# A change to a kernel

A Trainium2 kernel in raw Bass. Each change is traced through the code before it is run; then its result is given, and at the end why.

## The inputs

From the reference program:

~~~python
D_MODEL = 1024
BATCH = 1
SEQ = 512
DEPTH = 1
DEC_BATCH = 8
DEC_SEQ = 1
PAST_LEN = 4096
PAGE_SIZE = 128
A_HEADS = 8
A_HEAD_DIM = 64
A_WIDTH = A_HEADS * A_HEAD_DIM
DECAY_RANK = 64
ICLR_RANK = 64
GATE_RANK = 128
GN_EPS = 64e-5
B_HEADS = 8
B_HEAD_DIM = 64
B_WIDTH = B_HEADS * B_HEAD_DIM
Q_BLOCK = 128
SHIFT_COLS = 3 * A_WIDTH + DECAY_RANK + ICLR_RANK + GATE_RANK
FOX_COLS = 3 * B_WIDTH + B_HEADS
GATE_COLS = 2 * D_MODEL
IN_COLS = SHIFT_COLS + FOX_COLS + GATE_COLS
A_SPLITS = [A_WIDTH, 2 * A_WIDTH, 3 * A_WIDTH, 3 * A_WIDTH + DECAY_RANK, 3 * A_WIDTH + DECAY_RANK + ICLR_RANK]
PEER_HEADS = 8
PEER_N_KEYS = 128
PEER_N_EXPERTS = PEER_N_KEYS * PEER_N_KEYS
PEER_TOPK = 16
PEER_QDIM = 256
PEER_HALF = PEER_QDIM // 2
PEER_BLOCK = 128
DN_ALPHA = (2.0 * DEPTH) ** 0.25
DN_BETA = (8.0 * DEPTH) ** -0.25
LN_EPS = 1e-5
kernel_name = 'rwkv7_fox_peer_hybrid_step'
~~~

The reference program's inputs, by name, type and shape:

~~~text
x_prompt: float32 [1, 512, 1024]
x_sample: float32 [8, 1, 1024]
cache_k: float32 [1, 320, 128, 8, 64]
cache_v: float32 [1, 320, 128, 8, 64]
cache_logf: float32 [1, 320, 128, 8]
state_wkv: float32 [1, 8, 8, 64, 64]
state_shift: float32 [1, 8, 1792]
page_table: int32 [8, 32]
c_prompt: float32 [1, 1024]
c_sample: float32 [8, 1024]
w_ada: float32 [1, 1024, 6144]
b_ada: float32 [1, 6144]
w_in: float32 [1, 1024, 5384]
mu_shift: float32 [1, 1792]
w0: float32 [1, 512]
w2_decay: float32 [1, 64, 512]
a0: float32 [1, 512]
a2_iclr: float32 [1, 64, 512]
g2_gate: float32 [1, 128, 512]
k_k: float32 [1, 512]
k_a: float32 [1, 512]
r_k: float32 [1, 8, 64]
ln_x_w: float32 [1, 512]
ln_x_b: float32 [1, 512]
b_forget: float32 [1, 8]
w_up_a: float32 [1, 512, 1024]
w_up_b: float32 [1, 512, 1024]
w_o: float32 [1, 1024, 1024]
ln1_g: float32 [1, 1024]
ln1_b: float32 [1, 1024]
peer_wq: float32 [1, 1024, 2048]
peer_keys1: float32 [1, 128, 128]
peer_keys2: float32 [1, 128, 128]
peer_u: float32 [1, 16384, 1024]
peer_v: float32 [1, 16384, 1024]
ln2_g: float32 [1, 1024]
ln2_b: float32 [1, 1024]
~~~

## The kernel

This version passes the check below. Parts that the changes do not touch are left out, as marked.

~~~python
from contextlib import ExitStack
from itertools import chain
import numpy as np
import concourse.bass as bass
from concourse import mybir
P = 128
D = 1024
KD = D // P
T = 512
NT = T // P
NS = 8
TT = T + NS
H = 8
HD = 64
W = H * HD
NC = W // P
SHIFT = 3 * W + 64 + 64 + 128
MS = SHIFT // P
QCOL, KCOL, VCOL, FCOL = SHIFT, SHIFT + W, SHIFT + 2 * W, SHIFT + 3 * W
GCOL = FCOL + H
IN_COLS = GCOL + 2 * D
PAGES = 32
PAGE = 128
POOL = 320
RING = 8
C = 64
NCH = T // C
NG = NCH // 2
LEVELS = 6
PH = 8
KEYS = 128
TOP = 16
SLOTS = PH * TOP
ALPHA = 2.0 ** 0.25
LN_EPS = 1e-5
GN_EPS = 64e-5
DECAY = float(np.exp(-0.5))
SCALE = HD ** -0.5
NEG = -1.0e30
LOW = -3.0e38
CONST = {}
# ... lines 42 to 47 left out
CONST_COLS = _at
CONST_B = CONST["causal"][0]
CONST_C = CONST["headones"][0]
PAR = {}
# ... lines 52 to 56 left out
PAR_ROWS = _at
def constants():
    c = np.zeros((P, CONST_COLS), np.float32)
    p = np.arange(P)
    def put(name, value):
        at, n = CONST[name]
        c[:value.shape[0], at:at + n] = value
# ... lines 64 to 82 left out
    return c
(LOAD, PROJ, SAMPLE, FOX, PRE, STATE, CHAIN, MIX, OUT, QUERY, PEER) = range(11)
def place_buffers(buffers, limit):
    best = None
# ... lines 87 to 101 left out
        if top <= limit:
            return placed
        best = min(best or top, top)
    raise AssertionError((best, limit))
BUFFERS = [
    ("const", CONST_B, LOAD, PEER), ("const_b", CONST_C - CONST_B, LOAD, FOX),
    ("const_c", CONST_COLS - CONST_C, PRE, MIX), ("par", PAR_ROWS + 24, LOAD, MIX), ("c_t", KD * 9, LOAD, PRE),
    ("stats", 16, LOAD, PEER), ("eps", 2, LOAD, PEER),
    ("x_rows", NT * D, LOAD, LOAD), ("xs_rows", D, LOAD, LOAD), ("c_rows", 2 * D, LOAD, LOAD),
    ("par_rows", P, LOAD, LOAD), ("shift_rows", SHIFT, LOAD, LOAD), ("shift_t", MS * NS, LOAD, PROJ),
    ("logf_rows", 2 * D, LOAD, LOAD), ("prefix", 2 * D, LOAD, LOAD), ("page_tot", 64, LOAD, LOAD),
    ("ada_t", 16 * 9, LOAD, PROJ), ("ada_rows", 2 * 512, LOAD, LOAD), ("h_t", KD * TT, LOAD, MIX), ("w_f", KD * H, LOAD, PROJ),
    ("wring0", 4096, LOAD, QUERY), ("wring1", 4096, LOAD, QUERY),
    ("mix", MS * TT, PROJ, MIX), ("prev", MS * TT, PROJ, PROJ), ("z9", MS * 9, PROJ, PROJ),
    ("shift_out", 512, PROJ, SAMPLE),
    ("q_t", NC * T, PROJ, FOX), ("k_t", NC * T, PROJ, FOX), ("v_rows", NT * W, PROJ, FOX),
    ("k_rows", W, PROJ, SAMPLE), ("f", TT, PROJ, FOX), ("f2", TT, PROJ, FOX), ("logf_out", NT * H, PROJ, SAMPLE),
    ("qs", W, PROJ, SAMPLE), ("ks", W, PROJ, SAMPLE), ("vs", W, PROJ, CHAIN), ("bf", 16, LOAD, PROJ),
    ("qb", NS * W, PROJ, SAMPLE), ("pages", RING * W, PROJ, CHAIN), ("scores", H * 256, PROJ, CHAIN),
    ("bias", H * 256, LOAD, SAMPLE), ("small", 585, SAMPLE, SAMPLE), ("pn_rows", NS * H, SAMPLE, CHAIN),
    ("probs", 2 * T, FOX, FOX), ("probs_t", 2 * T, FOX, FOX), ("rowstat", 3 * NT * H, FOX, FOX),
    ("b_out", NC * TT, FOX, MIX),
    ("lora", 512 * 2, LOAD, PRE),
    ("bk", NC * NCH * P, PRE, CHAIN), ("rk", NC * NCH * P, PRE, CHAIN), ("kk", NC * TT, PRE, PRE),
    ("sig", NC * TT, PRE, PRE), ("iclr", NC * TT, PRE, PRE), ("t1", NC * TT, PRE, PRE),
    ("svec", 6 * NC * NS, PRE, STATE), ("snat", 6 * W, STATE, STATE), ("shead", 6 * HD, STATE, STATE),
    ("wkv", 2048, STATE, STATE), ("wkv_tmp", 2048, STATE, STATE), ("gate", NC * TT, PRE, MIX), ("lam", NC * NCH, PRE, CHAIN),
    ("so_rows", W, STATE, MIX), ("vm", 2 * W, CHAIN, CHAIN),
    ("g", 2 * H * P, CHAIN, CHAIN), ("bkn", 2 * NC * P, CHAIN, CHAIN), ("uv", 3 * W, CHAIN, CHAIN),
    ("inv", 2 * NC * C, CHAIN, CHAIN), ("inv_t", 2 * NC * C, CHAIN, CHAIN), ("y", 2 * NC * C, CHAIN, CHAIN),
    ("xt", 2 * NC * C, CHAIN, CHAIN), ("r_sb", NC * C, CHAIN, CHAIN), ("state", NC * C, CHAIN, CHAIN),
    ("o_t", NC * TT, CHAIN, MIX),
    ("n1", NC * TT, MIX, MIX), ("n2", NC * TT, MIX, MIX), ("mixed", KD * TT, MIX, OUT), ("sg", 2 * TT, MIX, MIX),
    ("sgs", KD * NS, MIX, MIX),
    ("x2", NT * D, OUT, OUT), ("xs2", D, OUT, OUT), ("an", 4 * D, MIX, OUT), ("bc", 3 * D, MIX, OUT), ("g2", D, MIX, PEER),
    ("bb", 4 * D, MIX, MIX), ("an_rows", 2 * 512, PRE, PRE),
    ("ln1", 2 * D, OUT, OUT), ("ln2", 2 * D, OUT, PEER), ("x1", 5 * D, OUT, PEER), ("h2", 5 * D, OUT, PEER), ("g2s", D, OUT, PEER),
    ("h2_t", KD * TT, OUT, QUERY), ("key_t", 2 * P, OUT, PEER), ("key_rows", 2 * P, OUT, OUT),
    ("qp", 16 * TT, QUERY, PEER), ("ta", 2048, QUERY, PEER), ("tb", 2048, QUERY, PEER),
    ("idx", 5 * SLOTS, QUERY, PEER), ("coef", 5 * SLOTS, QUERY, PEER), ("top", 1536, QUERY, PEER),
    ("rows", RING * D, QUERY, PEER), ("spread", 32 * P, PEER, PEER), ("idx_t", 2 * P, PEER, PEER),
    ("ids_row", NS * PAGES, LOAD, CHAIN), ("ids_col", 2, LOAD, LOAD), ("svalue", 32, STATE, STATE),
    ("so_col", 32, STATE, STATE), ("idx_f", 2 * SLOTS, QUERY, PEER), ("idx_s", NS, PEER, PEER),
    ("coef_s", NS * NS, PEER, PEER), ("gelu", 448, QUERY, PEER),
]
def psum_jobs():
    jobs = []
    def ring(*names):
        jobs.extend((n, None) for n in names)
    def fixed(bank, name):
        jobs.append((name, bank))
    ring("c_t", "ada0", "par", "ada1", "adat0", "ada2", "adat1", "ada3", "adat2", "adat3")
    ring(*[f"x{t}_{u}" for t in range(NT) for u in range(2)], "xs", "shift_t", "suffix", *[f"bias{u}" for u in range(4)])
    ring("qs", *[f"q{c}" for c in range(NC)], *[f"qb{b}" for b in range(NS)])
# ... lines 156 to 169 left out
    ring(*[f"{x}{c}" for x in ("dec", "iclr", "gate") for c in range(NC)])
    ring(*[f"norm{c}" for c in range(NC)], "norm_s", *[f"an{j}" for j in range(8)])
    ring(*[f"bonus{c}" for c in range(NC)], "bonus_s")
    ring(*[f"svec{i}" for i in range(6)], "so")
# ... lines 174 to 218 left out
    for name, bank in jobs:
# ... lines 220 to 224 left out
def gathers():
    order = [("u", 0, x) for x in range(SLOTS)]
    for t in range(NT - 1):
        for x in range(SLOTS):
            order += [("u", t + 1, x), ("v", t, x)]
    for x in range(SLOTS):
        order.append(("v", NT - 1, x))
        if x == 63:
            order += [("us", NT, b) for b in range(NS)]
        if x == 111:
            order += [("vs", NT, b) for b in range(NS)]
    return order
def token(x):
    return P // 4 * (x % 4) + x // 4
def hybrid_step(nc, x_prompt, x_sample, cache_k, cache_v, cache_logf, state_wkv, state_shift, page_table,
# ... lines 240 to 247 left out
    ALU = mybir.AluOpType
    ACT = mybir.ActivationFunctionType
    AX = mybir.AxisListType
    OFF = bass.IndirectOffsetOnAxis
    ds = bass.ds
    JOB = psum_jobs()
    GATHERS = gathers()
    PLACE_IN_RING = {what: i for i, what in enumerate(GATHERS)}
    limit = (nc.sbuf_usable_end - nc.sbuf_base - 64) // 4
    PLACE = place_buffers(BUFFERS, limit)
    ctx = ExitStack()
    with ctx:
        ctx.enter_context(nc.allow_non_contiguous_dma(reason="a page's index a partition"))
        arena = ctx.enter_context(nc.sbuf_tensor("arena", [P, limit], F32))
        bank_of = [ctx.enter_context(nc.psum_tensor(f"bank{i}", [P, 512], F32)) for i in range(8)]
        def sem(name):
            return ctx.enter_context(nc.semaphore(name))
        def buf(name):
            at, n, _, _ = PLACE[name]
            return arena[:, at:at + n]
        def const(name):
            at, n = CONST[name]
            part, base = ("const", 0) if at < CONST_B else ("const_b", CONST_B) if at < CONST_C else ("const_c", CONST_C)
            return buf(part)[:, at - base:at - base + n]
# ... lines 272 to 275 left out
        par = buf("par")[:, 0:PAR_ROWS]
        par_more = buf("par")[:, PAR_ROWS:PAR_ROWS + 24]
        one_minus_mu, one_minus_ka = par_more[:, 0:MS], par_more[:, MS:MS + NC]
        def param(name, a=0, b=None):
            at, n = PAR[name]
            return par[:, at + a:at + (n if b is None else b)]
        def blocks(name, n):
            return buf(name).rearrange("p (n x) -> p n x", n=n)
        h_t = blocks("h_t", KD)
        c_t = blocks("c_t", KD)
        ada_t = blocks("ada_t", 16)
# ... lines 287 to 295 left out
        def sm(a, b):
            return buf("small")[:, a:b]
# ... lines 298 to 310 left out
        an, bc, g2, ln1, ln2 = buf("an"), blocks("bc", 3), buf("g2"), blocks("ln1", 2), blocks("ln2", 2)
# ... lines 312 to 344 left out
        an_in = sem("an_in")
        mod_out = [sem("mod_out0"), sem("mod_out1")]
        key_in = sem("key_in")
        x2_in = sem("x2_in")
# ... lines 349 to 357 left out
        state_ready = sem("state_ready")
        a_ready = sem("a_ready")
        dev_squares = sem("dev_squares")
        h2_ready = sem("h2_ready")
        top_s_ready = sem("top_s_ready")
        coef_s_ready = sem("coef_s_ready")
        c_sigmoid = sem("c_sigmoid")
        f_abs = sem("f_abs")
        f_log = sem("f_log")
        shifted = sem("shifted")
        exps_ready = sem("exps_ready")
        norm_ready = sem("norm_ready")
        pre_acts = sem("pre_acts")
# ... lines 371 to 384 left out
        OUTPUTS = [0]
        def gathered_row(what):
            return gathered[:, PLACE_IN_RING[what] % RING, :]
        def wait_row(e, what):
            turn, j = divmod(PLACE_IN_RING[what], RING)
            e.wait_ge(row_in[j], 16 * (turn + 1))
        def wait_used(e, what):
            turn, j = divmod(PLACE_IN_RING[what], RING)
            e.wait_ge(row_free[j], turn + 1)
        def release(ins, what):
            ins.then_inc(row_free[PLACE_IN_RING[what] % RING], 1)
        wada = w_ada.rearrange("l (k p) n -> (l p) k n", p=P)
        win = w_in.rearrange("l (k p) n -> (l p) k n", p=P)
        WEIGHTS = [(f"ada{j}", [(wada[:, :, 512 * j:512 * (j + 1)], 0, 512)]) for j in range(4)]
        WEIGHTS += [("q", [(win[:, :, QCOL:QCOL + W], 0, 512)]), ("k", [(win[:, :, KCOL:KCOL + W], 0, 512)]),
                    ("v", [(win[:, :, VCOL:VCOL + W], 0, 512)])]
        WEIGHTS += [(f"z{j}", [(win[:, :, 512 * j:min(512 * (j + 1), SHIFT)], 0, min(512, SHIFT - 512 * j))])
                    for j in range(4)]
        WEIGHTS += [(f"an{j}", [(wada[:, :, 2 * D + 512 * j:2 * D + 512 * (j + 1)], 0, 512)]) for j in range(8)]
        for br, up in (("A", w_up_a), ("B", w_up_b)):
            wup = up.rearrange("l (k p) n -> (l p) k n", p=P)
# ... lines 406 to 412 left out
        WJOB = {name: i for i, (name, _) in enumerate(WEIGHTS)}
        def arrivals(i):
            return 16 * sum(len(parts) for j, (_, parts) in enumerate(WEIGHTS[:i + 1]) if j % 2 == i % 2)
        def slot(i, at, k, n):
            return wring[i % 2][:, at:at + k * n].rearrange("p (k n) -> p k n", k=k)
        def full(e, job):
            bank, n = JOB[job]
            e.wait_ge(bank_full[bank], n + 1)
        def read(e, job):
            bank, n = JOB[job]
            e.wait_ge(bank_free[bank], n + 1)
        def bank(job):
            return bank_of[JOB[job][0]]
        def make_link(e, step):
            count = [0]
            def link(ins, job=None, signal=None, at=None):
                if job is not None:
                    ins.then_inc(bank_free[JOB[job][0]], 1)
                    e.wait_ge(bank_free[JOB[job][0]], JOB[job][1] + 1)
                elif signal is not None:
                    ins.then_inc(signal, 1)
                    e.wait_ge(signal, at)
                else:
                    count[0] += 1
                    ins.then_inc(step, 1)
                    e.wait_ge(step, count[0])
            def tick(ins):
                count[0] += 1
                ins.then_inc(step, 1)
                return count[0]
            link.tick = tick
            return link
        def end_phase(e, phase):
            e.drain().then_inc(phase_end, 1)
            e.wait_ge(phase_end, 3 * (phase + 1))
        def col(name, n, i=0):
            return buf(name)[:, i:i + n]
# ... lines 450 to 456 left out
        def _(sp):
            def load(dst, src, signal):
                sp.dma_start(dst, src).then_inc(signal, 16)
            def store(dst, src):
                sp.dma_start(dst, src).then_inc(stored, 16)
                OUTPUTS[0] += 16
            def weights(*names):
                for name in names:
                    i = WJOB[name]
                    if i >= 2:
                        full(sp, last_use[WEIGHTS[i - 2][0]])
                    for src, at, n in WEIGHTS[i][1]:
                        load(slot(i, at, src.shape[1], n), src, w_in_slot[i % 2])
# ... lines 470 to 474 left out
            weights("ada0")
            load(buf("const_b"), consts[:, CONST_B:CONST_C], masks_in)
            for name, src in (("mu_shift", mu_shift), ("w0", w0), ("a0", a0), ("k_k", k_k), ("k_a", k_a),
                              ("r_k", r_k.rearrange("l h n -> l (h n)")), ("ln_x_w", ln_x_w), ("ln_x_b", ln_x_b),
# ... lines 479 to 486 left out
            load(buf("bf")[0:8, 8:16], b_forget.to_broadcast([8, H]), forget_in)
            load(buf("w_f").rearrange("p (k n) -> p k n", k=KD), win[:, :, FCOL:FCOL + H], wf_in)
            load(buf("lora")[0:64, 0:512], w2_decay.rearrange("l r n -> (l r) n"), lora_in)
            load(buf("lora")[64:128, 0:512], a2_iclr.rearrange("l r n -> (l r) n"), lora_in)
# ... lines 491 to 513 left out
            sp.wait_ge(stored, OUTPUTS[0])
            sp.sem_inc(proj_stored, 1)
            sp.wait_ge(phase_end, 3 * (FOX + 1))
            load(buf("const_c"), consts[:, CONST_C:CONST_COLS], masks_in)
            for j in range(8):
                read(sp, f"an{j}")
                load(scratch_m[:, 512 * j:512 * (j + 1)], buf("an_rows")[0:9, 512 * (j % 2):512 * (j % 2 + 1)], mod_out[j % 2])
                weights(f"an{j + 2}" if j < 6 else f"A{j - 6}")
            sp.wait_ge(phase_end, 3 * (PRE + 1))
            load(buf("wkv"), state_wkv.rearrange("l b h (e i) j -> (l b h e) (i j)", e=2), state_in)
            for i in range(6):
                read(sp, f"svec{i}")
            load(scratch.rearrange("k b w -> b k w"), buf("snat")[0:8, :].rearrange("b (k w) -> b k w", k=6), heads_out)
# ... lines 527 to 539 left out
            read(sp, "state")
            store(new_wkv_prompt.rearrange("l o h i j -> i (l o h) j"),
                  buf("y")[0:64, 0:512].rearrange("i (h j) -> i h j", h=H))
            sp.wait_ge(stored, OUTPUTS[0])
            sp.sem_inc(wkv_stored, 1)
            sp.wait_ge(phase_end, 3 * (CHAIN + 1))
            sp.wait_ge(mod_out[0], 4 * 16)
            sp.wait_ge(mod_out[1], 4 * 16)
            load(buf("bb"), b_ada[:, 2 * D:6 * D].to_broadcast([P, 4 * D]), an_in)
            load(buf("bc"), scratch_m[8:9, 0:3 * D].to_broadcast([P, 3 * D]), an_in)
            load(g2, scratch_m[8:9, 3 * D:4 * D].to_broadcast([P, D]), an_in)
            load(buf("an")[0:8, :], scratch_m[0:8, :], an_in)
            weights("A2", "A3", "B0", "B1", "B2", "B3", "wo0", "wo1")
            sp.wait_ge(phase_end, 3 * (MIX + 1))
            load(buf("key_rows")[:, 0:P], peer_keys1.rearrange("l n c -> (l n) c"), key_in)
            load(buf("key_rows")[:, P:2 * P], peer_keys2.rearrange("l n c -> (l n) c"), key_in)
# ... lines 556 to 568 left out
        def _(pool):
            pool.wait_ge(ids_in, 32)
            pages_logf = cache_logf.rearrange("l n s h -> (l n) (s h)")
            for t in range(2):
                nc.gpsimd.indirect_dma_start(buf("logf_rows")[:, t * D:(t + 1) * D], None, pages_logf[:, :],
                                             OFF(ap=buf("ids_col")[:, t:t + 1].bitcast(U32), axis=0)).then_inc(logf_in, 16)
            pool.wait_ge(phase_end, 3 * (LOAD + 1))
            ids = buf("ids_row")[0:1, :].bitcast(I32)
            for past, cache in enumerate((cache_k, cache_v)):
# ... lines 578 to 603 left out
        def _(pe):
            mm = nc.tensor.matmul
            def begin(job):
                b, n = JOB[job]
                if n:
                    pe.wait_ge(bank_free[b], n)
                return bank_of[b]
            def end(ins, job):
                ins.then_inc(bank_full[JOB[job][0]], 1)
            def weight(name, k, n, at=0):
                i = WJOB[name]
                pe.wait_ge(w_in_slot[i % 2], arrivals(i))
                return slot(i, at, k, n)
            def product_of(out, pairs, **more):
                for i, (a, b) in enumerate(pairs):
                    ins = mm(out, a, b, start=i == 0, stop=i == len(pairs) - 1, **more)
                return ins
            def turn(out, in_):
                n = in_.shape[0]
                at = in_.start_partition if isinstance(in_.start_partition, int) else in_.start_partition()
                return nc.tensor.transpose(out, in_, ident[at:at + n, at:at + n])
            pe.wait_ge(consts_in, 16)
            pe.wait_ge(silu_ready, 1)
            o = begin("c_t")
            for k in range(KD):
                ins = turn(o[:, 9 * k:9 * k + 9], buf("c_rows")[0:9, P * k:P * (k + 1)])
            end(ins, "c_t")
            read(pe, "c_t")
            def turn_ada(j):
                read(pe, f"ada{j}")
                o = begin(f"adat{j}")
                for m in range(4):
                    ins = turn(o[:, 9 * m:9 * m + 9], buf("ada_rows")[0:9, 512 * (j % 2) + P * m:512 * (j % 2) + P * (m + 1)])
                end(ins, f"adat{j}")
            for j in range(4):
                w = weight(f"ada{j}", KD, 512)
                end(product_of(begin(f"ada{j}")[0:9, :], [(c_t[:, k, :], w[:, k, :]) for k in range(KD)]), f"ada{j}")
                if j:
                    turn_ada(j - 1)
                else:
                    pe.wait_ge(par_in, 16 * len(PAR))
                    end(turn(begin("par")[:, 0:PAR_ROWS], buf("par_rows")[0:PAR_ROWS, :]), "par")
            turn_ada(3)
            pe.wait_ge(x_in, 32)
# ... lines 648 to 664 left out
            pe.wait_ge(prefix_ready, 1)
            end(product_of(begin("suffix")[:, 0:16], [(const("suffix"), buf("page_tot")[:, 0:16])]), "suffix")
            pe.wait_ge(tot_ready, 1)
            for u in range(4):
# ... lines 669 to 672 left out
                end(ins, f"bias{u}")
            end_phase(pe, LOAD)
            hs = [h_t[:, k, T:TT] for k in range(KD)]
            hp = [h_t[:, k, 0:T] for k in range(KD)]
            def rows_s(job, w):
                end(product_of(begin(job)[0:8, 0:w.shape[2]], [(hs[k], w[:, k, :]) for k in range(KD)]), job)
            def columns(job, w, m):
                end(product_of(begin(job)[:, :], [(w[:, k, P * m:P * (m + 1)], hp[k]) for k in range(KD)]), job)
            w = weight("q", KD, W)
            rows_s("qs", w)
            for c in range(NC):
                columns(f"q{c}", w, c)
            read(pe, "qs")
            for b in range(NS):
                end(product_of(begin(f"qb{b}")[:, :], [(rows[0:8, b, :], buf("qs")[0:8, :])]), f"qb{b}")
            w = weight("k", KD, W)
            rows_s("ks", w)
            for c in range(NC):
# ... lines 691 to 733 left out
            for i in range(NT * H + 2):
                if i < NT * H:
# ... lines 736 to 739 left out
                    mm(o[:, 0:n], rows[0:8, h, :], f2[0:8, 0:n], start=False, stop=False)
                    end(mm(o[:, n - P:n], ident, const("causal"), start=False, stop=True), f"qk{i}")
                if 1 <= i <= NT * H:
                    t = (i - 1) // H
# ... lines 744 to 748 left out
                if i >= 2:
# ... lines 750 to 753 left out
                    read(pe, f"pt{i - 2}")
                    ins = product_of(o6[a:a + HD, P * c:P * (c + 1)],
                                  [(v_rows[:, k, HD * h:HD * (h + 1)], probs_t[:, i % 2, P * k:P * (k + 1)])
                                   for k in range(t + 1)])
# ... lines 758 to 766 left out
            for i in (0, 2):
                w, x = kinds[i]
                for c in range(NC):
                    at = (NC * i + c) * NS
                    ins = mm(o[:, at:at + NS], w[:, P * c:P * (c + 1)], x[:, T:TT], start=True, stop=True)
            end(ins, "lora_s")
            o = begin("iclr_s")
            w, x = kinds[1]
            for c in range(NC):
                ins = mm(o[:, NS * c:NS * (c + 1)], w[:, P * c:P * (c + 1)], x[:, T:TT], start=True, stop=True)
            end(ins, "iclr_s")
            for name, (w, x) in zip(("dec", "iclr", "gate"), kinds):
                for c in range(NC):
                    end(mm(begin(f"{name}{c}")[:, :], w[:, P * c:P * (c + 1)], x[:, 0:T], start=True, stop=True), f"{name}{c}")
            pe.wait_ge(masks_in, 32)
            def head_sums(name, src):
                for c in range(NC):
                    end(mm(begin(f"{name}{c}")[:, :], const("headones"), src[:, c, 0:T], start=True, stop=True), f"{name}{c}")
                end(mm(begin(f"{name}_s")[:, 0:NC * NS], const("headones"), src[:, :, T:TT], start=True, stop=True), f"{name}_s")
            pe.wait_ge(squares_ready, 1)
            head_sums("norm", t1)
            for j in range(8):
                w = weight(f"an{j}", KD, 512)
                end(product_of(begin(f"an{j}")[0:9, :], [(c_t[:, k, :], w[:, k, :]) for k in range(KD)]), f"an{j}")
            pe.wait_ge(rk_product, 1)
            head_sums("bonus", buf("bk")[:, 0:NC * TT].rearrange("p (c t) -> p c t", c=NC))
            end_phase(pe, PRE)
            for i in range(6):
                o = begin(f"svec{i}")
                for c in range(NC):
# ... lines 797 to 805 left out
            def channels(gp):
                o = begin(f"vt{gp}")
                for n in (2 * gp, 2 * gp + 1):
                    read(pe, f"vo{n}")
                    for c in range(NC):
                        at = 2 * ((n % 2) * NC + c)
                        ins = mm(o[:, at:at + 2], buf("vm")[0:8, W * (n % 2) + P * c:W * (n % 2) + P * (c + 1)],
                                 ident[0:8, 2 * c:2 * c + 2], start=True, stop=True)
                end(ins, f"vt{gp}")
            def page_values(gp, point, points):
                for k in range(2 * PAGES * point // points, 2 * PAGES * (point + 1) // points):
# ... lines 817 to 820 left out
                    if pg == 0:
                        mm(vo, pn_rows[0:8, n, :], buf("vs")[0:8, :], start=True, stop=False)
                    j = pg % RING
                    pe.wait_ge(page_loaded[j], 16 * (32 + 4 * n + pg // RING + 1))
                    mm(vo, scores[:, :, n * PAGES + pg], pages[:, j, :],
                       start=False, stop=pg == PAGES - 1).then_inc(page_free[j], 1)
                    if pg == PAGES - 1:
# ... lines 828 to 852 left out
                def small(job, lhs, rhs):
                    o = begin(job)
                    for q, a in pairs:
                        ins = mm(o[a:a + C, C * q:C * (q + 1)], lhs[a:a + C, q, :], rhs[a:a + C, q, :],
                                 start=True, stop=True)
                    end(ins, job)
# ... lines 859 to 949 left out
            def key_scores(t, groups=range(4)):
                a, n = (P * t, P) if t < NT else (T, NS)
                for gg in groups:
                    o = begin(f"s{t}_{gg}")
                    for i in range(4):
                        m = 4 * gg + i
                        ins = mm(o[0:n, P * i:P * (i + 1)], qp[:, m, a:a + n], key_t[:, m % 2, :], start=True, stop=True)
                    end(ins, f"s{t}_{gg}")
# ... lines 958 to 968 left out
            def expert_values(t, x):
                acc = [bank(f"y{t}_{u}") for u in range(2)]
                j = x % 4
                wait_row(pe, ("v", t, x))
                for u in range(2):
                    ins = mm(acc[u][32 * j:32 * (j + 1), :], spread[:, token(x), :],
                             gathered_row(("v", t, x))[:, 512 * u:512 * (u + 1)], start=x < 4, stop=x >= SLOTS - 4)
                release(ins, ("v", t, x))
                if x == SLOTS - 1:
                    for u in range(2):
                        pe.drain().then_inc(bank_full[JOB[f"y{t}_{u}"][0]], 1)
            def index_columns(t):
                pe.wait_ge(idx_ready, PH * (t + 1))
                end(turn(begin(f"it{t}")[:, 0:P], idx_f[:, SLOTS * (t % 2):SLOTS * (t % 2 + 1)]), f"it{t}")
            key_scores(1)
            index_columns(0)
            for t in range(NT):
# ... lines 986 to 992 left out
                for x in range(SLOTS):
# ... lines 994 to 1001 left out
                    if t == NT - 1 and x == 63:
                        for b in range(NS):
                            for u in range(2):
                                end(mm(begin(f"hb{b}_{u}")[:, :], rows[0:8, b, :], h2[0:8, NT, 512 * u:512 * (u + 1)],
                                       start=True, stop=True), f"hb{b}_{u}")
                    if t == NT - 1 and x == 111:
                        acc = [begin(f"ys_{u}") for u in range(2)]
                        pe.wait_ge(coef_s_ready, 1)
                        for b in range(NS):
                            wait_row(pe, ("vs", NT, b))
                            for u in range(2):
                                ins = mm(acc[u][0:8, :], coef_s[:, b, :], gathered_row(("vs", NT, b))[:, 512 * u:512 * (u + 1)],
                                         start=b == 0, stop=b == NS - 1)
                            release(ins, ("vs", NT, b))
# ... lines 1016 to 1018 left out
        def _(act):
            link = make_link(act, scalar_step)
            fn = nc.scalar.activation
            def take(job, out, src, func=ACT.Copy, last=True, **more):
                full(act, job)
                link(fn(out, src, func, **more), job=job if last else None)
            act.wait_ge(c_in, 32)
            link(fn(buf("c_rows")[0:9, D:2 * D], buf("c_rows")[0:9, 0:D], ACT.Sigmoid), signal=c_sigmoid, at=1)
            take("c_t", buf("c_t"), bank("c_t")[:, 0:9 * KD])
            for j in range(4):
                if j >= 2:
                    full(act, f"adat{j - 2}")
                take(f"ada{j}", buf("ada_rows")[0:9, 512 * (j % 2):512 * (j % 2 + 1)], bank(f"ada{j}")[0:9, :])
                if j == 0:
                    take("par", par, bank("par")[:, 0:PAR_ROWS])
            act.wait_ge(ada_ready, 1)
            for t in range(NT):
                for k in range(4):
                    take(f"x{t}_0", h_t[:, k, P * t:P * (t + 1)], bank(f"x{t}_0")[:, P * k:P * (k + 1)],
                         ACT.Identity, last=k == 3, scale=ada_t[:, 8 + k, 8:9], bias=ada_t[:, k, 8:9])
            take("shift_t", buf("shift_t"), bank("shift_t")[:, 0:MS * NS])
            bias = blocks("bias", H)
            for u in range(4):
                t, h = u // 2, 4 * (u % 2)
                take(f"bias{u}", bias[:, h:h + 4, P * t:P * (t + 1)],
                     bank(f"bias{u}")[:, :].rearrange("p (h s) -> p h s", h=4))
            end_phase(act, LOAD)
            take("qs", buf("qs")[0:8, :], bank("qs")[0:8, :])
            for c in range(NC):
# ... lines 1048 to 1077 left out
            take("logf", buf("logf_out"), bank("logf")[:, 0:NT * H])
            end_phase(act, PROJ)
            act.wait_ge(shifted, 1)
            link(fn(buf("scores"), buf("scores"), ACT.Exp))
# ... lines 1082 to 1113 left out
                take(f"iclr{c}", iclr[:, c, 0:T], bank(f"iclr{c}")[:, :], ACT.Sigmoid, bias=param("a0", c, c + 1))
            for c in range(NC):
                take(f"gate{c}", gate[:, c, 0:T], bank(f"gate{c}")[:, :])
            def modulations(js):
                for j in js:
                    if j >= 2:
                        act.wait_ge(mod_out[j % 2], 16 * (j // 2))
                    take(f"an{j}", buf("an_rows")[0:9, 512 * (j % 2):512 * (j % 2 + 1)], bank(f"an{j}")[0:9, :])
            act.wait_ge(norm_ready, 1)
            link(fn(buf("t1"), buf("t1"), ACT.Sqrt), signal=pre_acts, at=1)
            modulations(range(5))
            act.wait_ge(logs_ready, 1)
            link(fn(buf("sig"), buf("sig"), ACT.Exp, scale=-DECAY), signal=pre_acts, at=2)
            act.wait_ge(logs_ready, 2)
            link(fn(buf("sig"), buf("iclr"), ACT.Exp, scale=-DECAY))
            link(fn(buf("iclr"), buf("iclr"), ACT.Exp, scale=DECAY), signal=pre_acts, at=3)
            modulations(range(5, 8))
            act.wait_ge(mod_out[0], 4 * 16)
            act.wait_ge(mod_out[1], 4 * 16)
            end_phase(act, PRE)
            for i in range(6):
                take(f"svec{i}", buf("snat")[0:8, W * i:W * (i + 1)], bank(f"svec{i}")[0:8, :])
            end_phase(act, STATE)
            take("so", o_t[:, :, T:TT], bank("so")[:, 0:NC * NS].rearrange("p (c b) -> p c b", c=NC))
            def channels(gp):
                o = bank(f"vt{gp}")[:, 0:4 * NC].rearrange("p (b c e) -> p e c b", b=2, e=2)
                for e in range(2):
                    part = slice(C * e, C * (e + 1))
                    take(f"vt{gp}", b_out[part, :, T + 2 * gp:T + 2 * gp + 2], o[part, e, :, :], last=e == 1)
# ... lines 1143 to 1186 left out
            def root(n, count):
                act.wait_ge(var_ready, count)
                link(fn(stats[0:n, 14:15], stats[0:n, 13:14], ACT.Sqrt, bias=eps[0:n, 0:1]), signal=root_ready, at=count)
# ... lines 1190 to 1197 left out
            def key_scores(t, groups=range(4)):
                n = P if t < NT else NS
                if t >= 2:
                    act.wait_ge(top_done, t - 1)
                for gg in groups:
                    take(f"s{t}_{gg}", buf("ta" if t % 2 == 0 else "tb")[0:n, 512 * gg:512 * (gg + 1)],
                         bank(f"s{t}_{gg}")[0:n, :])
            def gate_exp(t):
                n = P if t < NT else NS
                act.wait_ge(gate_ready, t + 1)
                link(fn(coef[0:n, t, :], coef[0:n, t, :], ACT.Exp), signal=gate_exps, at=t + 1)
            def gelu_exp(t):
                act.wait_ge(gelu_arg, t + 1)
                link(fn(gelu[:, 0:SLOTS], gelu[:, 0:SLOTS], ACT.Tanh, scale=0.7978845608028654), signal=gelu_tanh, at=t + 1)
# ... lines 1212 to 1236 left out
        def _(dve):
            link = make_link(dve, vector_step)
            tt, ts, stt = nc.vector.tensor_tensor, nc.vector.tensor_scalar, nc.vector.scalar_tensor_tensor
            red = nc.vector.tensor_reduce
            MUL, ADD, SUB, MAX, MIN = ALU.mult, ALU.add, ALU.subtract, ALU.max, ALU.min
            def along(x, shape, *axes):
                for a in axes:
                    x = x.unsqueeze(a)
                return x.to_broadcast(shape)
            link(nc.vector.memset(eps[:, 0:1], LN_EPS))
            link(nc.vector.memset(eps[:, 1:2], GN_EPS))
            dve.wait_ge(c_sigmoid, 1)
            link(tt(buf("c_rows")[0:9, 0:D], buf("c_rows")[0:9, 0:D], buf("c_rows")[0:9, D:2 * D], MUL),
                 signal=silu_ready, at=1)
            dve.wait_ge(logf_in, 32)
            dve.wait_ge(consts_in, 16)
# ... lines 1253 to 1258 left out
            link(nc.vector.tensor_copy(tot[:, 0:16], prefix[:, :, P - 1]), signal=prefix_ready, at=1)
            read(dve, "par")
            link(ts(one_minus_mu, param("mu_shift"), -1.0, 1.0, MUL, ADD))
            link(ts(one_minus_ka, param("k_a"), -1.0, 1.0, MUL, ADD))
            for j in range(4):
                full(dve, f"adat{j}")
                link(tt(ada_t[:, 4 * j:4 * j + 4, :], bank(f"adat{j}")[:, 0:36].rearrange("p (m b) -> p m b", m=4),
                        along(param("b_ada", 4 * j, 4 * j + 4), [P, 4, 9], 2), ADD), job=f"adat{j}")
            link(nc.vector.tensor_scalar_add(ada_t[:, 8:16, :], ada_t[:, 8:16, :], 1.0), signal=ada_ready, at=1)
            for t in range(NT):
                full(dve, f"x{t}_1")
                for k in range(4, KD):
                    link(ts(h_t[:, k, P * t:P * (t + 1)], bank(f"x{t}_1")[:, P * (k - 4):P * (k - 3)],
                            ada_t[:, 8 + k, 8:9], ada_t[:, k, 8:9], MUL, ADD), job=f"x{t}_1" if k == KD - 1 else None)
            full(dve, "xs")
            link(tt(h_t[:, :, T:TT], bank("xs")[:, 0:KD * NS].rearrange("p (k b) -> p k b", k=KD), ada_t[:, 8:16, 0:8], MUL),
                 job="xs")
            link(tt(h_t[:, :, T:TT], h_t[:, :, T:TT], ada_t[:, 0:8, 0:8], ADD))
            full(dve, "suffix")
            link(tt(tot[:, 16:32], bank("suffix")[:, 0:16], tot[:, 0:16], ADD), job="suffix")
            link(tt(prefix, along(tot[:, 16:32], [P, 2 * H, P], 2), prefix, SUB), signal=tot_ready, at=1)
            end_phase(dve, LOAD)
            for j in range(RING):
                dve.sem_inc(page_free[j], 1)
# ... lines 1283 to 1286 left out
                    def page_dot(j):
                        dve.wait_ge(page_loaded[j], b * 64 + gg * 16 + 16)
                        tt(pages[:, j, :], pages[:, j, :], qflat[:, ds(b * W, W)], MUL).then_inc(page_product, 1)
                    def page_sum(j):
                        dve.wait_ge(page_product, b * PAGES + gg * RING + (j + 1))
                        red(scores[:, :, ds(b * PAGES + gg * RING + j, 1)].rearrange("p h o -> p (h o)"),
                            pages[:, j, :].rearrange("p (h d) -> p h d", h=H), AX.X, ADD).then_inc(page_free[j], 1)
# ... lines 1294 to 1309 left out
            link(tt(buf("mix"), buf("mix"), buf("prev"), ADD))
            end_phase(dve, PROJ)
            s8 = buf("small")[0:8, :]
            link(tt(buf("qs")[0:8, :], buf("qs")[0:8, :], buf("ks")[0:8, :], MUL))
# ... lines 1314 to 1343 left out
            NR = NT * H
# ... lines 1345 to 1356 left out
            R, K, V = mix[:, 0:NC, :], mix[:, NC:2 * NC, :], mix[:, 2 * NC:3 * NC, :]
# ... lines 1358 to 1384 left out
            def chunked(x, a=0, b=P):
                return x[a:b, :, 0:T].rearrange("p c (n t) -> p c n t", n=NCH)
# ... lines 1387 to 1407 left out
            S = buf("wkv").rearrange("p (i j) -> p i j", j=HD)
            X = buf("wkv_tmp").rearrange("p (i j) -> p i j", j=HD)
# ... lines 1410 to 1507 left out
            def layer_norm(x, n):
                norms[0] += 1
                for u in range(2):
                    link(nc.vector.bn_stats(stats[0:n, 6 * u:6 * u + 6], x[:, 512 * u:512 * (u + 1)]))
                link(nc.vector.bn_aggr(stats[0:n, 12:14], stats[0:n, 0:12]), signal=var_ready, at=norms[0])
                dve.wait_ge(root_ready, norms[0])
                link(nc.vector.reciprocal(stats[0:n, 15:16], stats[0:n, 14:15]))
                link(ts(x, x, stats[0:n, 12:13], stats[0:n, 15:16], SUB, MUL))
                link(tt(x, x, ln1[0:n, 0, :], MUL))
                return tt(x, x, ln1[0:n, 1, :], ADD)
            def mod(i, t, n):
                return bc[:, i, :] if t < NT else an[0:8, i * D:(i + 1) * D]
# ... lines 1520 to 1534 left out
            def field(at, n):
                return top[:, at:at + n]
# ... lines 1537 to 1550 left out
            def done(n):
                dve.wait_ge(vector_step, n)
# ... lines 1553 to 1620 left out
            def index_columns(t):
                full(dve, f"it{t}")
                if t >= 2:
                    wait_used(dve, ("v", t - 2, SLOTS - 1))
                link(nc.vector.tensor_copy(idx_t[:, P * (t % 2):P * (t % 2 + 1)], bank(f"it{t}")[:, 0:P]), job=f"it{t}")
                dve.sem_inc(idx_t_ready, 1)
                yield
            def no_spread():
                for j in range(4):
                    ins = nc.vector.memset(spread[:, 32 * j:32 * (j + 1), :], 0.0)
                    if j < 3:
                        tick(ins)
                    else:
                        ins.then_inc(spread_zero, 1)
                    yield
            def gates_first(t):
                n = P if t < NT else NS
                gate_t = coef[0:n, t, :].rearrange("p (h k) -> p h k", h=PH)
                link(nc.vector.tensor_copy(smax[0:n], gate_t[:, :, 0]), signal=top_done, at=t + 1)
                tt(gate_t, gate_t, along(smax[0:n], [n, PH, TOP], 2), SUB).then_inc(gate_ready, 1)
                yield
# ... lines 1642 to 1657 left out
            def gelu_first(x, y, count):
                link(tt(y, x, x, MUL))
                link(ts(y, y, 0.044715, 1.0, MUL, ADD))
                tt(y, y, x, MUL).then_inc(gelu_arg, 1)
            def gelu_last(x, y, gate_x, out, signal, count):
                dve.wait_ge(gelu_tanh, count)
                n = tick(stt(y, y, 1.0, x, ADD, MUL))
                yield
                done(n)
                ins = stt(out, y, 0.5, gate_x, MUL, MUL)
                if signal is None:
                    done(tick(ins))
                else:
                    ins.then_inc(signal, 1)
                yield
# ... lines 1673 to 1704 left out
            def run(*steps):
                for step in steps:
                    for _ in step:
                        pass
# ... lines 1709 to 1768 left out
INPUTS = ["x_prompt", "x_sample", "cache_k", "cache_v", "cache_logf", "state_wkv", "state_shift", "page_table",
# ... lines 1770 to 1772 left out
OUTPUT_SHAPES = [(1, T, D), (NS, 1, D), (1, 1, T, H, HD), (1, 1, T, H, HD), (1, 1, T, H), (1, 1, H, HD, HD),
                 (1, 1, SHIFT), (1, NS, 1, H, HD), (1, NS, 1, H, HD), (1, NS, 1, H), (1, NS, H, HD, HD), (1, NS, SHIFT)]
def kernel(**inputs):
# ... lines 1776 to 1779 left out
    for name in INPUTS:
        a = np.ascontiguousarray(inputs[name])
        arrays[f"in_{name}"] = a
        args.append(nc.dram_tensor(f"in_{name}", a.shape, mybir.dt.from_np(a.dtype), kind="ExternalInput").ap())
    arrays["in_constants"] = constants()
    args.append(nc.dram_tensor("in_constants", (P, CONST_COLS), mybir.dt.float32, kind="ExternalInput").ap())
    args.append(nc.dram_tensor("scratch_heads", (6, NS, W), mybir.dt.float32, kind="Internal").ap())
    args.append(nc.dram_tensor("scratch_out", (NS, W), mybir.dt.float32, kind="Internal").ap())
    args.append(nc.dram_tensor("scratch_modulations", (NS + 1, 4 * D), mybir.dt.float32, kind="Internal").ap())
    for i, shape in enumerate(OUTPUT_SHAPES):
        args.append(nc.dram_tensor(f"out_{i}", shape, mybir.dt.float32, kind="ExternalOutput").ap())
# ... lines 1791 to 1794 left out
~~~

## The check

Each version is built for the chip and then run in the instruction-level simulator with its race detector on. The run must end, and the outputs must be finite and agree with the reference within bounds. A version can fail by a data race, a semaphore race, a deadlock, NaN or inf, wrong values, a read of memory that it has not written, or a refusal by the build. The simulator fills memory that was never written with NaN and refuses most reads of bytes that still belong to an earlier tile.

## Change 1, to the kernel above

~~~diff
--- before.py
+++ after.py
@@ -105,12 +105,12 @@
     raise AssertionError((best, limit))
 BUFFERS = [
     ("const", CONST_B, LOAD, PEER), ("const_b", CONST_C - CONST_B, LOAD, FOX),
-    ("const_c", CONST_COLS - CONST_C, PRE, MIX), ("par", PAR_ROWS + 24, LOAD, MIX), ("c_t", KD * 9, LOAD, PRE),
+    ("const_c", CONST_COLS - CONST_C, PRE, MIX), ("par", PAR_ROWS + 24, LOAD, MIX), ("c_t", KD * 32, LOAD, PRE),
     ("stats", 16, LOAD, PEER), ("eps", 2, LOAD, PEER),
     ("x_rows", NT * D, LOAD, LOAD), ("xs_rows", D, LOAD, LOAD), ("c_rows", 2 * D, LOAD, LOAD),
     ("par_rows", P, LOAD, LOAD), ("shift_rows", SHIFT, LOAD, LOAD), ("shift_t", MS * NS, LOAD, PROJ),
     ("logf_rows", 2 * D, LOAD, LOAD), ("prefix", 2 * D, LOAD, LOAD), ("page_tot", 64, LOAD, LOAD),
-    ("ada_t", 16 * 9, LOAD, PROJ), ("ada_rows", 2 * 512, LOAD, LOAD), ("h_t", KD * TT, LOAD, MIX), ("w_f", KD * H, LOAD, PROJ),
+    ("ada_t", 16 * 9, LOAD, PROJ), ("ada_rows", 2 * P, LOAD, LOAD), ("h_t", KD * TT, LOAD, MIX), ("w_f", KD * H, LOAD, PROJ),
     ("wring0", 4096, LOAD, QUERY), ("wring1", 4096, LOAD, QUERY),
     ("mix", MS * TT, PROJ, MIX), ("prev", MS * TT, PROJ, PROJ), ("z9", MS * 9, PROJ, PROJ),
     ("shift_out", 512, PROJ, SAMPLE),
@@ -134,7 +134,7 @@
     ("n1", NC * TT, MIX, MIX), ("n2", NC * TT, MIX, MIX), ("mixed", KD * TT, MIX, OUT), ("sg", 2 * TT, MIX, MIX),
     ("sgs", KD * NS, MIX, MIX),
     ("x2", NT * D, OUT, OUT), ("xs2", D, OUT, OUT), ("an", 4 * D, MIX, OUT), ("bc", 3 * D, MIX, OUT), ("g2", D, MIX, PEER),
-    ("bb", 4 * D, MIX, MIX), ("an_rows", 2 * 512, PRE, PRE),
+    ("bb", 4 * D, MIX, MIX), ("an_rows", 2 * P, PRE, PRE),
     ("ln1", 2 * D, OUT, OUT), ("ln2", 2 * D, OUT, PEER), ("x1", 5 * D, OUT, PEER), ("h2", 5 * D, OUT, PEER), ("g2s", D, OUT, PEER),
     ("h2_t", KD * TT, OUT, QUERY), ("key_t", 2 * P, OUT, PEER), ("key_rows", 2 * P, OUT, OUT),
     ("qp", 16 * TT, QUERY, PEER), ("ta", 2048, QUERY, PEER), ("tb", 2048, QUERY, PEER),
@@ -361,7 +361,7 @@
         h2_ready = sem("h2_ready")
         top_s_ready = sem("top_s_ready")
         coef_s_ready = sem("coef_s_ready")
-        c_sigmoid = sem("c_sigmoid")
+        c_zero, c_sigmoid = sem("c_zero"), sem("c_sigmoid")
         f_abs = sem("f_abs")
         f_log = sem("f_log")
         shifted = sem("shifted")
@@ -517,7 +517,9 @@
             load(buf("const_c"), consts[:, CONST_C:CONST_COLS], masks_in)
             for j in range(8):
                 read(sp, f"an{j}")
-                load(scratch_m[:, 512 * j:512 * (j + 1)], buf("an_rows")[0:9, 512 * (j % 2):512 * (j % 2 + 1)], mod_out[j % 2])
+                for m in range(4):
+                    load(scratch_m[:, 512 * j + P * m:512 * j + P * (m + 1)],
+                         buf("an_rows")[32 * m:32 * m + 9, P * (j % 2):P * (j % 2 + 1)], mod_out[j % 2])
                 weights(f"an{j + 2}" if j < 6 else f"A{j - 6}")
             sp.wait_ge(phase_end, 3 * (PRE + 1))
             load(buf("wkv"), state_wkv.rearrange("l b h (e i) j -> (l b h e) (i j)", e=2), state_in)
@@ -543,8 +545,8 @@
             sp.wait_ge(stored, OUTPUTS[0])
             sp.sem_inc(wkv_stored, 1)
             sp.wait_ge(phase_end, 3 * (CHAIN + 1))
-            sp.wait_ge(mod_out[0], 4 * 16)
-            sp.wait_ge(mod_out[1], 4 * 16)
+            sp.wait_ge(mod_out[0], 4 * 64)
+            sp.wait_ge(mod_out[1], 4 * 64)
             load(buf("bb"), b_ada[:, 2 * D:6 * D].to_broadcast([P, 4 * D]), an_in)
             load(buf("bc"), scratch_m[8:9, 0:3 * D].to_broadcast([P, 3 * D]), an_in)
             load(g2, scratch_m[8:9, 3 * D:4 * D].to_broadcast([P, D]), an_in)
@@ -632,12 +634,17 @@
             def turn_ada(j):
                 read(pe, f"ada{j}")
                 o = begin(f"adat{j}")
-                for m in range(4):
-                    ins = turn(o[:, 9 * m:9 * m + 9], buf("ada_rows")[0:9, 512 * (j % 2) + P * m:512 * (j % 2) + P * (m + 1)])
-                end(ins, f"adat{j}")
+                end(turn(o[:, 0:P], buf("ada_rows")[:, P * (j % 2):P * (j % 2 + 1)]), f"adat{j}")
+            def modulations(job):
+                w = weight(job, KD, 512)
+                o = begin(job)
+                for k in range(KD):
+                    for m in range(4):
+                        ins = mm(o[32 * m:32 * (m + 1), 0:P], c_t[:, k, :], w[:, k, P * m:P * (m + 1)],
+                                 start=k == 0, stop=k == KD - 1)
+                end(ins, job)
             for j in range(4):
-                w = weight(f"ada{j}", KD, 512)
-                end(product_of(begin(f"ada{j}")[0:9, :], [(c_t[:, k, :], w[:, k, :]) for k in range(KD)]), f"ada{j}")
+                modulations(f"ada{j}")
                 if j:
                     turn_ada(j - 1)
                 else:
@@ -786,8 +793,7 @@
             pe.wait_ge(squares_ready, 1)
             head_sums("norm", t1)
             for j in range(8):
-                w = weight(f"an{j}", KD, 512)
-                end(product_of(begin(f"an{j}")[0:9, :], [(c_t[:, k, :], w[:, k, :]) for k in range(KD)]), f"an{j}")
+                modulations(f"an{j}")
             pe.wait_ge(rk_product, 1)
             head_sums("bonus", buf("bk")[:, 0:NC * TT].rearrange("p (c t) -> p c t", c=NC))
             end_phase(pe, PRE)
@@ -1024,11 +1030,12 @@
                 link(fn(out, src, func, **more), job=job if last else None)
             act.wait_ge(c_in, 32)
             link(fn(buf("c_rows")[0:9, D:2 * D], buf("c_rows")[0:9, 0:D], ACT.Sigmoid), signal=c_sigmoid, at=1)
-            take("c_t", buf("c_t"), bank("c_t")[:, 0:9 * KD])
+            act.wait_ge(c_zero, 1)
+            take("c_t", c_t[:, :, 0:9], bank("c_t")[:, 0:9 * KD].rearrange("p (k b) -> p k b", k=KD))
             for j in range(4):
                 if j >= 2:
                     full(act, f"adat{j - 2}")
-                take(f"ada{j}", buf("ada_rows")[0:9, 512 * (j % 2):512 * (j % 2 + 1)], bank(f"ada{j}")[0:9, :])
+                take(f"ada{j}", buf("ada_rows")[:, P * (j % 2):P * (j % 2 + 1)], bank(f"ada{j}")[:, 0:P])
                 if j == 0:
                     take("par", par, bank("par")[:, 0:PAR_ROWS])
             act.wait_ge(ada_ready, 1)
@@ -1117,8 +1124,8 @@
             def modulations(js):
                 for j in js:
                     if j >= 2:
-                        act.wait_ge(mod_out[j % 2], 16 * (j // 2))
-                    take(f"an{j}", buf("an_rows")[0:9, 512 * (j % 2):512 * (j % 2 + 1)], bank(f"an{j}")[0:9, :])
+                        act.wait_ge(mod_out[j % 2], 64 * (j // 2))
+                    take(f"an{j}", buf("an_rows")[:, P * (j % 2):P * (j % 2 + 1)], bank(f"an{j}")[:, 0:P])
             act.wait_ge(norm_ready, 1)
             link(fn(buf("t1"), buf("t1"), ACT.Sqrt), signal=pre_acts, at=1)
             modulations(range(5))
@@ -1128,8 +1135,8 @@
             link(fn(buf("sig"), buf("iclr"), ACT.Exp, scale=-DECAY))
             link(fn(buf("iclr"), buf("iclr"), ACT.Exp, scale=DECAY), signal=pre_acts, at=3)
             modulations(range(5, 8))
-            act.wait_ge(mod_out[0], 4 * 16)
-            act.wait_ge(mod_out[1], 4 * 16)
+            act.wait_ge(mod_out[0], 4 * 64)
+            act.wait_ge(mod_out[1], 4 * 64)
             end_phase(act, PRE)
             for i in range(6):
                 take(f"svec{i}", buf("snat")[0:8, W * i:W * (i + 1)], bank(f"svec{i}")[0:8, :])
@@ -1243,6 +1250,7 @@
                 for a in axes:
                     x = x.unsqueeze(a)
                 return x.to_broadcast(shape)
+            nc.vector.memset(buf("c_t"), 0.0).then_inc(c_zero, 1)
             link(nc.vector.memset(eps[:, 0:1], LN_EPS))
             link(nc.vector.memset(eps[:, 1:2], GN_EPS))
             dve.wait_ge(c_sigmoid, 1)
@@ -1262,7 +1270,7 @@
             link(ts(one_minus_ka, param("k_a"), -1.0, 1.0, MUL, ADD))
             for j in range(4):
                 full(dve, f"adat{j}")
-                link(tt(ada_t[:, 4 * j:4 * j + 4, :], bank(f"adat{j}")[:, 0:36].rearrange("p (m b) -> p m b", m=4),
+                link(tt(ada_t[:, 4 * j:4 * j + 4, :], bank(f"adat{j}")[:, 0:P].rearrange("p (m b) -> p m b", m=4)[:, :, 0:9],
                         along(param("b_ada", 4 * j, 4 * j + 4), [P, 4, 9], 2), ADD), job=f"adat{j}")
             link(nc.vector.tensor_scalar_add(ada_t[:, 8:16, :], ada_t[:, 8:16, :], 1.0), signal=ada_ready, at=1)
             for t in range(NT):
~~~

### Trace

1. The diff in order.
   - `c_t` grows from 72 to 256 columns (LOAD to PRE). `ada_rows` (LOAD) and `an_rows` (PRE) shrink from 1024 to 256.
   - New semaphore `c_zero`.
   - SP sends each `an{j}` as four DMAs of [9, 128] into `scratch_m`, counted on `mod_out[j % 2]`. SP waits at CHAIN's end become 4 * 64.
   - PE `turn_ada` becomes one [128, 128] transpose. A new `modulations(job)` issues 8 * 4 matmuls, used for `ada0..3` and `an0..7`.
   - ACT waits `c_zero` and writes `c_t[:, :, 0:9]`. The `ada`/`an` copies become [128, 128], and the `mod_out` waits become 64 * (j // 2) and 4 * 64.
   - DVE zeroes `c_t` first, and the `adat` read becomes a [P, 4, 32] view cut to 9.

2. Who writes `c_t` before PE reads it? `blocks("c_t", KD)` now gives [128, 8, 32]. DVE's first instruction is `nc.vector.memset(buf("c_t"), 0.0).then_inc(c_zero, 1)`, over all 256 columns. ACT does `act.wait_ge(c_zero, 1)` and then copies bank columns 0..71, seen as [128, 8, 9], into columns 0..8 of every block. That layout matches PE's `o[:, 9 * k:9 * k + 9]`. The copy's link raises `bank_free` for job `c_t`, and PE waits for it with `read(pe, "c_t")`. The chain memset, ACT, PE is complete, and columns 9..31 hold zero. The memset waits on nothing, so no cycle forms.

3. Are the matmuls legal, and do the groups disturb each other? For k = 0, m = 0..3 the output is `o[32 * m:32 * (m + 1), 0:P]`, starting at partitions 0, 32, 64 and 96. The stationary operand is [128, 32] and the moving one [128, 128]. Each has start=True, with four groups open in one bank. The Trainium skill's PSUM page states that `first_mm` clears the bank only over the quadrants written, and that groups in different quadrants of a bank are independent. M = 32 fills exactly one quadrant. At k = 1 quadrant 0 still has its bits set and adds; k = 7 stops each. The contraction is over all 128 rows, so there is a single row tile, and different column tiles may share a bank. No clearing reaches a neighbour.

4. One increment covers 32 matmuls: `end(ins, job)` on k = 7, m = 3. Could ACT read quadrant 0 early? The Trainium skill's TensorE page says matmuls complete in program order and that an increment on the last tile's matmul is sound. The same increment frees the weight slot through `full(sp, last_use[...])`, whose table is unseen but still keyed by job. The sequence inside the helper is `weight` and then `begin`, as in the removed lines, so both waits survive.

5. Values for `ada{j}`: bank row 32m + b, column c holds modulation row b, column 512j + 128m + c; rows 32m + 9 to 32m + 31 hold 0 times finite weights. ACT copies all 128 partitions, so no unwritten row goes on. The transpose takes n = 128, at = 0 and `ident[0:128, 0:128]`, giving o[p, 32m + b]. DVE's view `[:, :, 0:9]` at m picks exactly that for `ada_t[:, 4j + m, b]`, and the bias broadcast is [P, 4, 9]. For j = 0 that is chunks 0..3, for j = 3 chunks 12..15. Shapes agree.

6. Reuse of `ada_rows`: half j % 2 is columns 0..127 or 128..255. At j = 2 ACT waits `full(act, "adat0")`, meaning PE's transpose of half 0 is finished; at j = 3 it waits for `adat1`. PE's `turn_ada(j - 1)` still has `read(pe, f"ada{j}")` with its own index. Order is kept.

7. `an_rows` and `mod_out`: after `read(sp, "an0")`, four DMAs go out from partitions 0..8, 32..40, 64..72 and 96..104, columns 0..127, into `scratch_m` columns 0, 128, 256 and 384. Each adds 16, so 64 per job. Could partial counts from a later job satisfy ACT's wait at j = 2 for 64? The DMAs of j = 2 are issued only after ACT has copied `an2`, which follows that wait, so 64 means all four of j = 0. At j = 4 the wait is 128, at j = 6 it is 192, and the odd half uses 64, 128, 192 for j = 3, 5, 7. The total per half is 4 * 64 = 256, matching both end waits. The last destination, j = 7 and m = 3, is columns 3968..4095 of 4096.

8. Readers of `scratch_m` printed (`bc`, `g2`, `an`) follow SP's two waits for 256. The `bb` load reads `b_ada` and is unaffected. Any use of `mod_out` or `c_t` in left-out lines cannot be judged.

9. Does a cycle arise between SP and PE in PRE? SP at j sends after ACT's copy, then `weights(f"an{j + 2}")` waits for an earlier product. PE at `an{j + 2}` needs that slot. ACT copies 0..4, then waits for `logs_ready`, then copies 5..7; the structure is unchanged, and the extra DMAs wait for nothing. Progress continues.

10. Space: LOAD falls by 584 columns and PRE by 584. PROJ, SAMPLE and FOX grow by 184 columns, or 736 bytes. PROJ is the large one. Columns: `mix` + `prev` 14560; `z9`, `shift_out`, `shift_t`, `ada_t`, `w_f` 958; `h_t` 4160; rings 8192; `q_t`, `k_t`, `v_rows` 6144; `k_rows` 512; `f`, `f2`, `logf_out` 1072; `qs`, `ks`, `vs` 1536; `bf` 16; `qb`, `pages` 8192; `scores`, `bias` 4096; `lora` 1024; `ids_row`, `stats`, `eps` 274; `c_t` 256. That makes 50992 columns, 203968 bytes. With 208 KiB, or 53248 columns, about 2256 remain for `par`, `const`, `const_b` and the base. Identity, the nine row selectors, causal and suffix matrices are plausibly 128 + 1152 + 128 + 128, and `par` is at most 152 columns, which would leave less than 600. The constant table and the search in `place_buffers` are left out, so the total cannot be closed. This is an open risk of refusal rather than a shown fault.

11. Shifted placement changes which buffers share columns. `an_rows` is written by ACT after FOX's `end_phase` and read by DMAs that ACT awaits before ending PRE, so its own life is closed. `c_t`'s last reader, PE in `modulations("an7")`, precedes `end_phase(pe, PRE)`.

12. Weighing: the riskiest new access is four interleaved accumulation groups in one bank, closed by `o[32 * m:32 * (m + 1), 0:P]` aligning each group with one quadrant. Counts, layouts and waits all agree. What remains is tight PROJ space, where only 184 columns were added. The forecast is a pass, with a build refusal over space as the main alternative.

Verdict before the run: it passes the check (chance of passing: 83 in 100).

### Result

The version passed the check. It also gave the right result on a Trainium2 chip.

## Why change 1 passed

A near version failed with a data race:

~~~text
PsumBankConflict: PSUM bank conflict (core 0): PE WRITE(bank4) and the earlier PE WRITE(bank4) both use PSUM bank 4, partitions 0-31, and nothing orders them: the earlier instruction is PE instruction #74 and engine PE is only synchronized with PE instructions through #40. PSUM collision: two Tensor Engine matmuls from different row tiles (stationary operands at SBUF partitions 0 and 32, tiling mode 32x128) write the same PSUM bank quadrant (partitions 0-127 and 0-127) without ordering. The PE array runs different row tiles of one tiling mode concurrently; on trn2 this is NRT error 1004 (PSUM_COLLISION) at 4 or more fp32 columns per matmul and silently wrong sums at 1-2 columns.
[cut]
~~~

From that version to this one:

~~~diff
--- before.py
+++ after.py
@@ -635,7 +635,5 @@
                 read(pe, f"ada{j}")
                 o = begin(f"adat{j}")
-                for m in range(4):
-                    ins = turn(o[:, 9 * m:9 * m + 9], buf("ada_rows")[32 * m:32 * m + 9, P * (j % 2):P * (j % 2 + 1)])
-                end(ins, f"adat{j}")
+                end(turn(o[:, 0:P], buf("ada_rows")[:, P * (j % 2):P * (j % 2 + 1)]), f"adat{j}")
             def modulations(job):
                 w = weight(job, KD, 512)
@@ -1273,5 +1271,5 @@
             for j in range(4):
                 full(dve, f"adat{j}")
-                link(tt(ada_t[:, 4 * j:4 * j + 4, :], bank(f"adat{j}")[:, 0:36].rearrange("p (m b) -> p m b", m=4),
+                link(tt(ada_t[:, 4 * j:4 * j + 4, :], bank(f"adat{j}")[:, 0:P].rearrange("p (m b) -> p m b", m=4)[:, :, 0:9],
                         along(param("b_ada", 4 * j, 4 * j + 4), [P, 4, 9], 2), ADD), job=f"adat{j}")
             link(nc.vector.tensor_scalar_add(ada_t[:, 8:16, :], ada_t[:, 8:16, :], 1.0), signal=ada_ready, at=1)
~~~

The rule comes from the message and from the Trainium skill's PSUM page: matmuls from different row tiles of one tiling mode must not write one PSUM bank quadrant unordered. A transpose is a PE matmul, and its row tile follows from where its operands start in SBUF.

The new layout puts modulation rows at partitions 0, 32, 64 and 96, so turning them back is the easiest place to break this. The near version looped over `buf("ada_rows")[32 * m:32 * m + 9, ...]`, each turn writing all 128 partitions of the same bank. Its message names stationary operands at partitions 0 and 32 in mode 32x128; likely the m = 0 and m = 1 turns of one `adat` job, since the pair is not named. Disjoint columns did not help, and queue order does not separate concurrent row tiles.

This version issues `end(turn(o[:, 0:P], buf("ada_rows")[:, P * (j % 2):P * (j % 2 + 1)]), f"adat{j}")`: one transpose over all 128 rows, hence no second row tile. In the kernel before the change the four turns all read partitions 0 to 8, one row tile.

`modulations` does write four parts of one bank, but each matmul contracts all 128 rows and fills its own quadrant through `o[32 * m:32 * (m + 1), 0:P]`. Those are column tiles, which may share a bank.

The trace in hindsight. The forecast was right. Step 3 decided the matmuls: full contraction, one quadrant each, "a single row tile". Step 5 has the fact that closes the other place, "n = 128, at = 0", but uses it only for values. It never asks whether turning rows at 32m would split into row tiles, and step 12 ranks only the matmul groups. Recounted: 64 per `an` job, 256 per half, and 50992 listed columns in PROJ, leaving 2256 of 53248. Step 10 rested on left-out constants and a guess at mask sizes; the pass settles that the placement fits. Step 4's `last_use` table and step 8's unseen readers were also open, and the pass shows no fault there.

To carry over. When a change spreads PE operands over start partitions 0, 32, 64 and 96, check each matmul and transpose for its row tile as well as its output quadrant. Column tiles may share a bank, but short operands of one tiling mode at different start partitions that write the same bank quadrant collide unless something orders them.
